# A change to a kernel

A Trainium2 kernel in raw Bass. Each change is traced through the code before it is run; then its result is given, and at the end why.

## The inputs

From the reference program:

~~~python
D_MODEL = 1024
BATCH = 1
SEQ = 256
DEPTH = 2
DEC_BATCH = 1
DEC_SEQ = 32
PAST_LEN = 256
CHUNK = 64
Q_BLOCK = 128
N_A_LAYERS = DEPTH // 2
N_B_LAYERS = DEPTH - N_A_LAYERS
MLA_HEADS = 12
QK_NOPE_DIM = 64
QK_ROPE_DIM = 32
V_HEAD_DIM = 64
Q_LORA = 384
KV_LORA = 256
ROPE_BASE = 10000.0
DIFF_HEADS = 6
DIFF_DIM = 64
MEM_LEN = 256
MEM_HEADS = 4
MEM_DIM = 64
MEM_WIDTH = MEM_HEADS * MEM_DIM
MAIN_WIDTH = MLA_HEADS * V_HEAD_DIM
MIX_WIDTH = MAIN_WIDTH + MEM_WIDTH
A_IN = Q_LORA + KV_LORA + QK_ROPE_DIM + MEM_WIDTH
B_Q = DIFF_HEADS * 2 * DIFF_DIM
B_IN = B_Q + MEM_WIDTH
B_V = DIFF_HEADS * 2 * DIFF_DIM
NUM_BUCKETS = 32
MAX_DISTANCE = 128
N_EXPERTS = 16
N_GROUPS = 4
EXPERTS_PER_GROUP = N_EXPERTS // N_GROUPS
TOP_K = 2
D_EXPERT = 512
DN_ALPHA = (2 * DEPTH) ** 0.25
DN_BETA = (8 * DEPTH) ** -0.25
EPS = 1e-6
kernel_name = 'yoco_mla_diffattn_grouped_moe_stream_step'
~~~

The reference program's inputs, by name, type and shape:

~~~text
x_prompt: float32 [1, 256, 1024]
x_sample: float32 [1, 32, 1024]
cache_mla_ckv: float32 [1, 1, 256, 256]
cache_mla_kpe: float32 [1, 1, 256, 32]
cache_diff_k: float32 [1, 256, 6, 2, 64]
cache_diff_v: float32 [1, 256, 6, 128]
cache_mem_k: float32 [2, 1, 256, 4, 64]
cache_mem_v: float32 [2, 1, 256, 4, 64]
mem_prompt: float32 [1, 256, 1024]
w_in_a: float32 [1, 1024, 928]
q_norm_g: float32 [1, 384]
kv_norm_g: float32 [1, 256]
w_uq: float32 [1, 384, 1152]
w_ukv: float32 [1, 256, 1536]
w_in_b: float32 [1, 1024, 1024]
w_kv_shared: float32 [1024, 1536]
lambda_q1: float32 [1, 64]
lambda_k1: float32 [1, 64]
lambda_q2: float32 [1, 64]
lambda_k2: float32 [1, 64]
diff_norm_g: float32 [1, 128]
rel_bias: float32 [32, 6]
w_mem_kv: float32 [2, 1024, 512]
w_out: float32 [2, 1024, 1024]
ln1_g: float32 [2, 1024]
ln1_b: float32 [2, 1024]
ln2_g: float32 [2, 1024]
ln2_b: float32 [2, 1024]
router_w: float32 [1024, 16]
router_bias: float32 [16]
expert_w_gate: float32 [2, 16, 1024, 512]
expert_w_up: float32 [2, 16, 1024, 512]
expert_w_down: float32 [2, 16, 512, 1024]
~~~

## The kernel

This version passes the check below. Parts that the changes do not touch are left out, as marked.

~~~python
import math
from contextlib import ExitStack
import numpy as np
import concourse.bass as bass
from concourse import mybir
F32 = mybir.dt.float32
I32 = mybir.dt.int32
BF16 = mybir.dt.bfloat16
U32 = mybir.dt.uint32
ALU = mybir.AluOpType
ACT = mybir.ActivationFunctionType
AX = mybir.AxisListType
D = 1024
SEQ, DEC, PAST, MEM = 256, 32, 256, 256
# ... lines 15 to 18 left out
P = 128
KC = D // P
AH, NOPE, ROPE, VD = 12, 64, 32, 64
QKD = NOPE + ROPE
QL, KVL = 384, 256
BH, BD = 6, 64
BQ = BH * 2 * BD
# ... lines 26 to 39 left out
EPS = 1e-6
MASKED = -1e30
LAM_INIT = 0.8 - 0.6 * math.exp(-0.3 * 1)
# ... lines 43 to 56 left out
def shape_constants():
    c = np.zeros((P, CONST_W), np.float32)
    def put(name, rows, value):
        a, n = CONST[name]
        c[rows, a:a + n] = value
# ... lines 62 to 69 left out
    scale = np.float32(QKD ** -0.5)
    put("rotq", slice(0, NOPE), scale)
    put("rotq", slice(NOPE, QKD), scale * np.concatenate([cos.T, cos.T]))
    put("rotq", slice(QKD, P), scale * np.concatenate([-sin.T, sin.T]))
# ... lines 74 to 83 left out
    large = 8 + sum((n >= edge).astype(int) for edge in (12, 16, 23, 32, 46, 64, 91))
    bucket = np.where(d > 0, 16, 0) + np.where(n < 8, n, large)
    return c, (bucket[None, :] == np.arange(32)[:, None]).astype(np.float32)
def encoder_step(nc, ins, outs):
    ctx = ExitStack()
    with ctx:
        def sem(name):
            return ctx.enter_context(nc.semaphore(name))
# ... lines 92 to 108 left out
        ring = [base.cut(SLOT) for _ in range(6)]
# ... lines 110 to 116 left out
        g_diff = base.cut(2 * BD)
        eps_col = base.cut(1)
        lam_rows = base.cut(4, BD)
        lam_s = base.cut(8)
        map_coef = base.cut(1)
        bn = base.cut(3, 12)
# ... lines 123 to 132 left out
        def cst(name, rows=slice(0, P)):
            a, n = CONST[name]
            return const[rows, a:a + n]
# ... lines 136 to 138 left out
        mix = za.cut(3, D)
# ... lines 140 to 165 left out
        kd_feat = zb.cut(BH, NK)
        qd_feat = zb.cut(BH, NT)
        qm1_feat = zb.cut(2, NT)
        bias_p = zb.cut(BH, 384)
# ... lines 170 to 179 left out
        head_ss = zb.cut(3, BH)
        zt = Region(ckv_at - 4 * NT, ckv_at)
        rel_tab, onehot, bias_row = zt.cut(BH), zt.cut(BIAS_W), zt.cut(BIAS_W)
# ... lines 183 to 234 left out
        bias_dram = nc.dram_tensor("bias_rows", (BH, BIAS_ROWS, BIAS_W), F32, kind="Internal").ap()
# ... lines 236 to 239 left out
        bias_out = sem("bias_out"); bias_p_in = sem("bias_p_in"); diff_in = sem("diff_in"); mem1_in = sem("mem1_in")
        smem_in = sem("smem_in")
        ln_in = sem("ln_in")
        x_cleared = sem("x_cleared"); raw_cleared = sem("raw_cleared")
        presets = sem("presets"); r_cleared = sem("r_cleared")
        w_in = {n: sem("w_" + n) for n in ("mem0", "mem1", "ina", "uq", "ukv", "out0", "kvs0", "kvs1", "kvs2", "inb", "out1")}
        up_in = [sem(f"up_in{b}") for b in range(3)]
        dn_in = [sem(f"dn_in{j}") for j in range(3)]
        proj_ready = sem("proj_ready")
        evac = {"a": sem("evac_act"), "v": sem("evac_dve")}
        act_own = sem("act_own"); dve_own = sem("dve_own"); pool_own = sem("pool_own")
        kv_done = sem("kv_done")
        kpe_ready = sem("kpe_ready"); kpe_spread = sem("kpe_spread")
        cq_ready = sem("cq_ready"); kv_root = sem("kv_root")
        wq_ready = sem("wq_ready")
        scores_ready = sem("scores_ready"); stats_ready = sem("stats_ready"); exp_done = sem("exp_done")
# ... lines 256 to 262 stand in the diff
        pick_ready = sem("pick_ready"); starts_ready = sem("starts_ready")
        logits_ready = sem("logits_ready")
        logits_taken = sem("logits_taken")
        sort_ready = sem("sort_ready"); x_sorted = sem("x_sorted"); rows_in = sem("rows_in")
        tail_ready = sem("tail_ready")
        packed = sem("packed"); first_turned = sem("first_turned")
        first_taken = {"a": sem("first_taken_act"), "v": sem("first_taken_dve")}
        rows_turned = sem("rows_turned"); rows_taken = {"a": sem("rows_taken_act"), "v": sem("rows_taken_dve")}
        xg_ready = sem("xg_ready"); up_done = sem("up_done"); sig_ready = sem("sig_ready"); h_ready = sem("h_ready")
        ht_ready = sem("ht_ready"); ht_copied = sem("ht_copied"); down_done = sem("down_done"); y_copied = sem("y_copied")
        y_stored = [sem(f"y_stored{j}") for j in range(2)]
        back_in = [sem(f"back_in{t}") for t in range(3)]
        pair_ready = sem("pair_ready"); pair_turned = sem("pair_turned"); pair_taken = sem("pair_taken")
        pair_copied = sem("pair_copied"); part_ready = sem("part_ready"); tile_ready = sem("tile_ready")
        OV = ("ov_w", "ov_xg", "ov_gu", "ov_sig", "ov_h", "ov_ht", "ov_htc", "ov_y", "ov_yc", "ov_st", "ov_dve")
        ov = [{n: sem(f"{n}_{l}") for n in OV} for l in range(DEPTH)]
        out_mem = sem("out_mem"); out_kv = sem("out_kv"); out_dk = sem("out_dk"); out_y = sem("out_y")
        RING0, RING = 5, 3
        diff_jobs = [n + str(h) for h in range(BH) for n in ("qd", "kt")]
        diff_jobs = diff_jobs[0:6] + ["qm0"] + diff_jobs[6:8] + ["kts"] + diff_jobs[8:] + ["qm1"]
        stages = [
            ("memx", "av" * 2), ("x0", "vavav"), ("bias", "v"), ("memkv", "av"), ("memt0", "av"),
# ... lines 285 to 295 left out
            job0[name] = len(order)
            order += who
            for n in range(job0[name], len(order)):
                job_bank.append(6 + n % 2 if name in diff_jobs else RING0 if name == "kvs" else RING0 + n % RING)
        def emptied(n):
            return evac[order[n]], order[:n + 1].count(order[n])
        def ring_bank(n):
            return bank[job_bank[n]]
        def bank_free(n):
            m = max((i for i in range(n) if job_bank[i] == job_bank[n]), default=None)
            return None if m is None else emptied(m)
        def mine(name, who):
            a = job0[name]
            s = dict(stages)[name]
            return [(k, a + k) for k in range(len(s)) if s[k] == who]
        def job_end(name):
            return job0[name] + len(dict(stages)[name])
        steps = [[("mp", h) for h in range(MH)] + [("ms", 0)]
                 + [s for g in range(3) for s in [("ap", 4 * g + k) for k in range(4)] + [("as", g)]],
                 [("dp", 0), ("dp", 1), ("dp", 2), ("mp", 0), ("dp", 3), ("ds", 0), ("mp", 1), ("dp", 4), ("dp", 5), ("ds", 1),
                  ("ds", 2), ("mp", 2), ("mp", 3), ("ms", 0)]]
        beside = {0: ("qd0", "kt0"), 1: ("qd1", "kt1"), 2: ("qd2", "kt2"), 3: ("qm0",), 4: ("qd3", "kt3", "kts"),
                  6: ("qd4", "kt4"), 7: ("qd5", "kt5"), 9: ("qm1",)}
        SEGS = {"mp": [(0, 256), (256, 512)], "ap": [(0, 128), (128, 384)], "dp": [(0, 128), (128, 384)]}
        BLOCKS = {"mp": [(0, 0, 0), (0, 1, 128), (1, 0, 256), (1, 1, 384)],
                  "ap": [(0, 0, 0), (1, 0, 128), (1, 1, 256)], "dp": [(0, 0, 0), (1, 0, 128), (1, 1, 256)]}
        NS = [len(s) for s in steps]
        def s_bank(l, n, m=0):
            return bank[(0, 1, 4)[n % 3] if l == 0 else ((0, 1), (4, 5))[m][n % 2]]
        WARM = ([128] * 6, [0] * 6)
        T_LAG, O_LAG = 2, 3
        w_mem = [ring[i][:, :].rearrange("p (k f) -> p k f", k=KC) for i in (0, 2)]
        mem_in1 = ring[3][:, 0:2 * D].rearrange("p (t d) -> p t d", t=2)
        mem_feat1 = ring[3][:, 2 * D:4 * D].rearrange("p (k m) -> p k m", k=KC)
        w_ina = [ring[2 + i][:, 0:4 * A_IN].rearrange("p (k f) -> p k f", k=4) for i in range(2)]
        w_uq = ring[4][:, 0:3 * AH * QKD].rearrange("p (k f) -> p k f", k=3)
        w_q = arena[:, 0:3 * AH * P].rearrange("p (k h f) -> p k h f", k=3, h=AH)
        w_ukv = ring[5][:, 0:2 * AH * 128].rearrange("p (k f) -> p k f", k=2)
        w_out = [ring[2 + i][:, :].rearrange("p (k f) -> p k f", k=4) for i in range(2)]
        w_kvs = [ring[i][:, :].rearrange("p (k f) -> p k f", k=KC) for i in (5, 2, 3)]
        w_inb = [ring[i][:, :].rearrange("p (k f) -> p k f", k=4) for i in (0, 1)]
        gu = [arena[:, 2 * j * SLOT:2 * (j + 1) * SLOT].rearrange("p (u k f) -> p u k f", u=2, k=KC) for j in range(2)]
# ... lines 338 to 341 left out
        def stores(l, e):
            return sum(stored(m) for m in range(l)) + e // 2 + 1
        def stored(l):
            return NE // 2 - PAIR[l]
        def copied(l, e):
            return sum(2 * stored(m) for m in range(l)) + e + 1
        def pairs(l):
            return sum(PAIR[:l])
# ... lines 350 to 375 left out
        class Own:
# ... lines 377 to 383 left out
            def settle(self):
                self.eng.wait_ge(*self.last)
        @block.sync
        def _(sp):
# ... lines 388 to 408 left out
            sp.dma_start(g_diff, ins["diff_norm_g"][0].partition_broadcast(P)).then_inc(small_in, 16)
# ... lines 410 to 424 left out
            def load_up(l, e, buffer, s):
                for u, name in enumerate(("expert_w_gate", "expert_w_up")):
                    src = ins[name][l][bass.ds(e, 1)].rearrange("o (p k) f -> (o p) k f", k=KC)
                    sp.dma_start(buffer[:, u], src).then_inc(s, 16)
            def load_down(l, e, j, s):
                src = ins["expert_w_down"][l].rearrange("e (h p c) n -> e p h c n", h=2, c=2)
                for h in range(2):
                    sp.dma_start(dn[j][:, h], src[bass.ds(e, 1), :, h].rearrange("o p c n -> (o p) c n")).then_inc(s, 16)
            def experts(l, before_gu0, before_down, before_gu1):
# ... lines 434 to 442 left out
                sp.wait_ge(o_ready, sum(NS[:l + 1]))
# ... lines 444 to 495 left out
            def skewed(first_query, heads, rows, cols):
                a = BIAS_D0 - first_query
                v = flat[heads, a:a + P * (BIAS_W - 1)].rearrange("h (q w) -> q h w", w=BIAS_W - 1)
                return v[0:rows, :, 0:cols]
            sp.dma_start(bias_p[:, :, 0:P], skewed(0, slice(0, BH), P, P)).then_inc(bias_p_in, 16)
            sp.dma_start(bias_p[:, :, P:3 * P], skewed(P, slice(0, BH), P, 2 * P)).then_inc(bias_p_in, 16)
            for j in range(4):
                sp.dma_start(bias_s[32 * j:32 * j + 32], skewed(SEQ, slice(j // 2, BH, 2), DEC, NSK)).then_inc(bias_p_in, 16)
# ... lines 504 to 533 left out
        def _(pe):
# ... lines 535 to 561 left out
            def attention(l):
                s0 = sum(NS[:l])
                def scores(n):
                    kind, h = steps[l][n]
                    if l == 0 and n >= 3:
                        pe.wait_ge(exp_done, s0 + n - 2)
                    if l == 1 and n >= 2:
                        pe.wait_ge(stats_ready if steps[1][n - 2][0] in ("dp", "ds") else exp_done, s0 + n - 1)
                    b = s_bank(l, n)
                    if kind in ("mp", "ms"):
                        q, kt = (qm_feat, mem_kt) if l == 0 else (qm1_feat, mem_kt1)
                    if kind == "mp" and l == 1:
                        for n_ in (job0["memt1"], job0["memt1"] + 1, job0[f"qm{h // 2}"]):
                            pe.wait_ge(*emptied(n_))
                    if kind == "mp":
# ... lines 577 to 580 left out
                    elif kind == "ms":
# ... lines 582 to 597 left out
                    elif kind == "dp":
# ... lines 599 to 608 left out
                    elif kind == "ds":
                        if h == 0:
                            pe.wait_ge(*emptied(job0["kts"]))
                        for j in range(4):
                            m, hd = j % 2, 2 * h + j // 2
                            last = mm(b[32 * j:32 * j + 32, 0:NSK], qd_feat[64 * m:64 * m + 64, hd, SEQ:NT],
                                      kd_feat[64 * m:64 * m + 64, hd, SAMPLE_KEY:NK], start=True, stop=True,
                                      tile_position=(64 * m, 32 * j))
                    last.then_inc(scores_ready, 1)
                def turn(n):
                    kind, h = steps[l][n]
# ... lines 620 to 632 left out
                    else:
                        nk = MEM if kind == "ms" else NSK
# ... lines 635 to 638 left out
                def values(n):
                    kind, h = steps[l][n]
# ... lines 641 to 646 left out
                    w = {"mp": MD, "ap": VD, "dp": 2 * BD}.get(kind)
                    if kind in BLOCKS:
                        v = mv if kind == "mp" else v_all
# ... lines 650 to 654 left out
                    elif kind == "ds":
# ... lines 656 to 663 left out
                    else:
                        nk, v, c0, h0 = (MEM, smv, 0, 0) if kind == "ms" else (NSK, v_all, 2, 4 * h)
# ... lines 666 to 676 left out
                for n in range(NS[l] + O_LAG):
                    if l == 0 and n < NS[0] and n >= 5 and (n - 5) % 5 == 0:
                        keys_queries((n - 5) // 5)
                    if n < NS[l]:
# ... lines 681 to 684 left out
                    if 0 <= n - T_LAG < NS[l]:
                        turn(n - T_LAG)
                    if n >= O_LAG:
                        values(n - O_LAG)
# ... lines 689 to 706 left out
            def queries_keys(name):
                b = fill(name)
                if name == "kts":
                    pe.wait_ge(*emptied(job0["kvs"]))
                    for h in range(BH):
                        last = tr(b[:, DEC * h:DEC * h + DEC], k_new[0:DEC, 2, P * h:P * h + P], ident[0:DEC, 0:DEC])
                elif name[0] == "q":
                    c = int(name[2]) + (BH if name[1] == "m" else 0)
# ... lines 715 to 904 left out
            b = fill("bias")
            mm(b[0:BH, 0:BIAS_W], rel_tab[0:32, :], onehot[0:32, :], start=True, stop=True).then_inc(proj_ready, 1)
# ... lines 907 to 991 left out
            to_features("mixt0", mix, mix_ready, 0)
# ... lines 993 to 1036 left out
            to_features("mixt1", mix, mix_ready, 3)
# ... lines 1038 to 1043 left out
        def _(ac):
# ... lines 1045 to 1075 left out
            for k, b in jobs("ckv"):
# ... lines 1077 to 1083 left out
                own.settle()
                own(f(kv_sq[0:n, :], ckv_raw[0:n, k, 0:KVL], ACT.Square, accum_out=row_sum[0:n, 0, k:k + 1]))
                own.settle()
            own(f(row_sum[:, 1, 0:3], row_sum[:, 0, 0:3], ACT.Sqrt, bias=eps_col, scale=1.0 / KVL), kv_root)
# ... lines 1088 to 1092 left out
            for k, b in jobs("cqss"):
                out_of(f(cq_rstd, b[:, 0:NT], ACT.Sqrt, bias=eps_col, scale=1.0 / QL))
# ... lines 1095 to 1099 left out
            def attention(l):
                s0 = sum(NS[:l])
                def exps(n):
                    kind, h = steps[l][n]
# ... lines 1104 to 1108 left out
                    if kind in ("mp", "ap"):
                        for i, (a, z) in enumerate(SEGS[kind]):
                            last = f(p[:, a:z], b[:, a:z], ACT.Exp, bias=neg_max[:, n % 3, i:i + 1],
                                     accum_out=row_sum[:, n % 3, i:i + 1])
                            if i == 0:
                                own(last)
                    elif kind == "dp":
                        for m in range(2):
                            for i, (a, z) in enumerate(SEGS[kind]):
                                c = 2 * i + m
                                last = f(prob1[:, n % 3, m, a:z], prob1[:, n % 3, m, a:z], ACT.Exp,
                                         bias=neg_max[:, n % 3, c:c + 1], accum_out=row_sum[:, n % 3, c:c + 1])
                                if (m, i) != (1, 1):
                                    own(last)
                    else:
                        nk = MEM if kind == "ms" else NSK
                        src = p[:, 0:nk] if kind == "ds" else b[:, 0:nk]
                        last = f(p[:, 0:nk], src, ACT.Exp, bias=neg_max[:, n % 3, 0:1],
                                 accum_out=row_sum[:, n % 3, 0:1])
                    own(last, exp_done)
                def turned(n):
                    kind, h = steps[l][n]
                    ac.wait_ge(pt_ready, s0 + n + 1)
                    pt = (prob_t if l == 0 else prob1_t)[:, n % 2, :]
                    w = {"mp": 512, "ap": 384, "dp": 384}.get(kind, 2 * P)
                    last = nc.scalar.copy(pt[:, 0:w], bank[2][:, 0:w])
                    if kind in ("as", "ds"):
                        own(last)
                        last = nc.scalar.copy(pt[0:DEC, 2 * P:3 * P], bank[2][0:DEC, 2 * P:3 * P])
                    own(last, pt_copied)
                def squares(n):
                    kind, h = steps[l][n]
                    if kind == "dp":
                        ac.wait_ge(o_ready, s0 + n + 1)
                        for t in range(2):
                            own(nc.scalar.mul(mix[:, t, P * h:P * h + P], bank[3][:, P * t:P * t + P],
                                              row_inv[:, n % 3, 2 * t:2 * t + 1]), o_copied if t else None)
                    ac.wait_ge(o_copied, s0 + n + 1)
# ... lines 1147 to 1153 stand in the diff
                            dst = qd_feat if name[1] == "d" else qm1_feat
                            out_of(nc.scalar.mul(dst[:, int(name[2]), :], b[:, 0:NT], BD ** -0.5))
                if l == 1:
                    new_queries(0)
                for n in range(NS[l] + O_LAG):
                    if l == 0 and n < NS[0] and n >= 5 and (n - 5) % 5 == 0:
                        keys_queries((n - 5) // 5)
                    if l == 1 and n < NS[l]:
                        exps(n)
                        new_queries(n + 1)
                    if 0 <= n - T_LAG < NS[l]:
                        turned(n - T_LAG)
                    if l == 0 and n < NS[l]:
                        exps(n)
                    if n >= O_LAG and steps[l][n - O_LAG][0] in ("dp", "ds"):
                        squares(n - O_LAG)
            def keys_queries(g):
                for k, b in jobs(f"kq{g}"):
                    own(nc.scalar.copy(k_feat[0:NOPE, g % 2, k, 0:NK // 2], b[0:NOPE, 0:NK // 2]))
                    out_of(nc.scalar.copy(k_feat[0:NOPE, g % 2, k + 1, 0:NK // 2], b[NOPE:P, 0:NK // 2]))
            def root(n, t):
                ac.wait_ge(var_ready, ln_at(n, t))
                own(f(rstd[:, t, :], mean_var[:, t, 1:2], ACT.Sqrt, bias=eps_col, scale=1.0), var_root)
            def new_kv(t):
                for c, b in jobs(f"kvs{t}"):
                    moves = kvs_moves(t, c, b)
                    if c:
                        ac.wait_ge(ln_done, 6)
                    for d, s in moves[:-1]:
                        own(nc.scalar.copy(d, s))
                    out_of(nc.scalar.copy(*moves[-1]))
            def act_expert(j):
                return f(act[:, j, :], bank[j][:, 0:256], ACT.Exp, scale=-1.0)
            def fill_xg(j, at):
                at = ac.value_load(starts[0:1, at], min_val=0, max_val=PACK)
                return nc.scalar.copy(xg[:, j], xs[:, bass.ds(at, CAP), :].rearrange("p s k -> p k s"))
            def experts(l):
# ... lines 1191 to 1238 left out
                with ac.If(more > 0):
# ... lines 1240 to 1242 left out
                    with ac.Fori(0, NE) as e:
                        with ac.Fori(0, PASSES - 1) as q:
                            n = (PASSES - 1) * e + q
                            fill_xg(0, bass.ds(NE * q + NE + e, 1)).then_inc(o["ov_xg"], 1)
# ... lines 1247 to 1251 left out
                            for c in range(2):
                                ac.dma_start(y_dram[bass.ds(CAP * e + ROWS * q + ROWS, CAP), 512 * c:512 * c + 512],
                                             y_out[64 * c:64 * c + 64, 0, :]).then_inc(o["ov_st"], 16)
                            ac.wait_ge(o["ov_st"], 32 * n + 32)
            def after_attention(l):
# ... lines 1257 to 1266 left out
                own(f(r_exp[:, 0:2 * NE], bank[0][:, 0:2 * NE], ACT.Exp, scale=-1.0))
                own(f(r_exp[0:DEC, 2 * NE:3 * NE], bank[0][0:DEC, 2 * NE:3 * NE], ACT.Exp, scale=-1.0), logits_taken)
# ... lines 1269 to 1272 left out
                for t in range(3):
                    if l == 0 and t == 1:
                        copies("x2a", feat_dst)
                    root(2 * l + 1, t)
                    if l == 0 and t < 2:
                        k, b = next(memkv1)
                        own(nc.scalar.copy(mem_raw1[:, 0, k, :], b[:, 0:MW]))
                        out_of(nc.scalar.copy(mem_v1[:, k, :], b[:, MW:2 * MW]))
            attention(0)
            after_attention(0)
            new_kv(0)
            copies("x2b", lambda k, b: feat_dst(k + 2, b))
            new_kv(1)
            for k, b in jobs("memt1"):
                out_of(nc.scalar.copy(mem_kt1[:, k].rearrange("p c m -> p (c m)"), b[:, :]))
            copies("x2c", lambda k, b: feat_dst(k + 4, b))
# ... lines 1289 to 1296 stand in the diff
            own = Own(ve, dve_own)
            V = nc.vector
            tt, ts, stt, red = V.tensor_tensor, V.tensor_scalar, V.scalar_tensor_tensor, V.tensor_reduce
            def step(ins, s=None):
                own(ins, s)
                own.settle()
            def jobs(name):
                for k, n in mine(name, "v"):
                    ve.wait_ge(proj_ready, n + 1)
                    yield k, ring_bank(n)
            def out_of(ins):
                own(ins, evac["v"])
            def copies(name, dst):
                for k, b in jobs(name):
                    d, s = dst(k, b)
                    out_of(V.tensor_copy(d, s))
# ... lines 1313 to 1325 left out
            copies("bias", lambda k, b: (bias_row[0:BH, :], b[0:BH, 0:BIAS_W]))
            copies("memkv", lambda k, b: (mem_k0[:, k, :], b[:, :]))
            ve.wait_ge(evac["a"], order[:job0["memkv"] + 1].count("a"))
            own.settle()
# ... lines 1330 to 1332 left out
            for i in range(2):
                step(tt(lam_rows[:, 2 * i, :], lam_rows[:, 2 * i, :], lam_rows[:, 2 * i + 1, :], ALU.mult))
                step(red(lam_s[:, i:i + 1], lam_rows[:, 2 * i, :], AX.X, ALU.add), lam_sum if i else None)
# ... lines 1336 to 1338 left out
            step(V.reciprocal(row_sum[:, 1, 0:3], row_sum[:, 1, 0:3]))
            for t in range(3):
                own(stt(ckv_new[:, t, 0:KVL], ckv_raw[:, t, 0:KVL], row_sum[:, 1, t:t + 1], g_kv, ALU.mult, ALU.mult))
# ... lines 1342 to 1349 left out
            step(tt(ckv_new[:, :, KVL + 16:KVL + 32], rope_t[:, 0], rope_t[:, 1], ALU.add), kv_done)
# ... lines 1351 to 1362 left out
            step(V.reciprocal(cq_rstd, cq_rstd))
            for c in range(3):
                step(stt(cq_feat[:, c, :], cq_feat[:, c, :], g_q[:, c:c + 1], cq_rstd, ALU.mult, ALU.mult),
# ... lines 1366 to 1375 left out
            step(ts(lam_s[:, 5:6], lam_s[:, 4:5], LAM_INIT, -1.0, ALU.add, ALU.mult))
# ... lines 1377 to 1385 left out
            def attention(l):
                s0 = sum(NS[:l])
                def stats(n):
                    kind, h = steps[l][n]
# ... lines 1390 to 1394 left out
                    if kind in ("ap", "mp"):
# ... lines 1396 to 1398 left out
                    elif kind == "dp":
                        ve.wait_ge(pt_ready, s0 + n - 2)
                        for m in range(2):
                            own(tt(prob1[:, n % 3, m, :], s_bank(l, n, m)[:, 0:384], bias_p[:, h, :], ALU.add))
                        own.settle()
                        for i, (a, z) in enumerate(SEGS[kind]):
                            own(red(nm[:, 2 * i:2 * i + 2], prob1[:, n % 3, :, a:z], AX.X, ALU.max, negate=True),
                                stats_ready if i else None)
                    elif kind == "ds":
                        ve.wait_ge(pt_ready, s0 + n - 2)
                        p = prob1[:, n % 3].rearrange("p a b -> p (a b)")[:, 0:NSK]
                        step(tt(p, b[:, 0:NSK], bias_s[:, h, :], ALU.add))
                        own(red(nm[:, 0:1], p, AX.X, ALU.max, negate=True), stats_ready)
                    else:
                        nk = MEM if kind == "ms" else NSK
                        own(red(nm[:, 0:1], b[:, 0:nk], AX.X, ALU.max, negate=True), stats_ready)
                def post(n):
                    kind, h = steps[l][n]
                    own.settle()
                    ve.wait_ge(exp_done, s0 + n + 1)
                    if n >= 3 and steps[l][n - 3][0] == "dp":
                        ve.wait_ge(o_copied, s0 + n - 2)
                    rs, ri = row_sum[:, n % 3, :], row_inv[:, n % 3, :]
                    if kind in ("mp", "ap"):
                        own(V.reciprocal(ri[:, 0:2], rs[:, 0:2]), probs_ready)
                        return
                    p = prob[:, n % 2, :] if l == 0 else prob1[:, n % 3].rearrange("p a b -> p (a b)")
                    if kind == "dp":
                        step(V.reciprocal(ri[:, 0:4], rs[:, 0:4]))
                        step(stt(ri[:, 1:4:2], ri[:, 1:4:2], lam_s[:, 5:6], rs[:, 0:4:2], ALU.mult, ALU.mult))
                        for i, (a, z) in enumerate(SEGS[kind]):
                            own(stt(prob1[:, n % 3, 0, a:z], prob1[:, n % 3, 1, a:z], ri[:, 2 * i + 1:2 * i + 2],
                                    prob1[:, n % 3, 0, a:z], ALU.mult, ALU.add), probs_ready if i else None)
                        return
                    nk = MEM if kind == "ms" else NSK
                    step(V.reciprocal(ri[:, 0:1], rs[:, 0:1]))
# ... lines 1435 to 1440 stand in the diff
                        return
                    ve.wait_ge(o_ready, s0 + n + 1)
                    b = bank[3]
                    if kind in ("mp", "ap"):
                        c = (MAIN if kind == "mp" else 0) + 64 * h
                        own(tt(mix[:, 0:2, c:c + 64], b[:, 0:P].rearrange("p (q d) -> p q d", q=2),
                               row_inv[:, n % 3, 0:2].unsqueeze(2).broadcast_to([P, 2, 64]), ALU.mult), o_copied)
                    elif kind == "ds":
                        for j in range(2):
                            own(V.tensor_copy(mix[0:DEC, 2, 256 * h + P * j:256 * h + P * (j + 1)],
                                              b[DEC * j:DEC * (j + 1), 0:P]), o_copied if j else None)
                    else:
                        c = MAIN if kind == "ms" else 256 * h
                        for j in range(4):
                            own(V.tensor_copy(mix[0:DEC, 2, c + 64 * j:c + 64 * (j + 1)], b[DEC * j:DEC * (j + 1), 0:64]),
                                o_copied if j == 3 else None)
                def new_keys(n):
                    for name in beside.get(n, ()):
                        for k, b in jobs(name):
                            if name == "kts":
                                out_of(V.tensor_copy(kd_feat[:, :, 512:NK],
                                                     b[:, 0:BH * DEC].rearrange("p (h n) -> p h n", n=DEC)))
                            else:
                                out_of(V.tensor_copy(kd_feat[:, int(name[2]), 0:512], b[:, :]))
                if l == 0:
                    ve.wait_ge(out_mem, 32)
                else:
                    new_keys(0)
                for n in range(NS[l] + O_LAG):
                    if l == 0 and n < NS[0] and n >= 5 and (n - 5) % 5 == 0:
                        if n == 5:
                            ve.wait_ge(kpe_spread, 1)
                            ve.wait_ge(bias_out, 16)
                        keys_queries((n - 5) // 5)
                    if n < NS[l]:
                        stats(n)
                    if 1 <= n <= NS[l]:
                        post(n - 1)
                    if l == 1:
# ... lines 1480 to 1485 stand in the diff
                    for d, s in moves[:-1]:
                        own(V.tensor_copy(d, s))
                    out_of(V.tensor_copy(*moves[-1]))
            def ln_half(t, c):
                own(V.bn_stats(bn[:, t, 6 * c:6 * c + 6], x_tok[:, t, 512 * c:512 * c + 512]))
            def ln_stats(n, t):
                own.settle()
                step(V.bn_aggr(mean_var[:, t, :], bn[:, t, :]), var_ready)
                x = x_tok[:, t, :]
                ve.wait_ge(ln_in, 32 * (n + 1))
                own(stt(x, x, mean_var[:, t, 0:1], (ln1_par, ln2_par)[n % 2][:, 0, :], ALU.subtract, ALU.mult))
            def ln_finish(n, t):
                ve.wait_ge(var_root, ln_at(n, t))
                step(V.reciprocal(rstd[:, t, :], rstd[:, t, :]))
                x = x_tok[:, t, :]
                own(stt(x, x, rstd[:, t, :], (ln1_par, ln2_par)[n % 2][:, 1, :], ALU.mult, ALU.add), ln_done)
            def route(l):
                for_rows = lambda v: v.rearrange("p (g e) -> p g e", e=EPG)
                ve.wait_ge(logits_taken, l + 1)
                step(ts(score, r_exp, 1.0, None, ALU.add))
                step(V.reciprocal(score, score))
                step(tt(biased.rearrange("p (t e) -> p t e", e=NE), score.rearrange("p (t e) -> p t e", e=NE),
                        router_b.unsqueeze(1).broadcast_to([P, 3, NE]), ALU.add))
                def ranks(src, n, g, e, out):
# ... lines 1510 to 1516 left out
                    step(tt(g, g, e, ALU.add))
                    step(red(out.rearrange("p (g i) -> p g i", i=4), g4, AX.X, ALU.add))
                ranks(biased, 12, gt, eq, rank)
                step(stt(best, rank, 2.0, biased, ALU.is_lt, ALU.mult))
                step(red(gsum, for_rows(best), AX.X, ALU.add))
                ranks(gsum, 3, ggt, geq, gsel)
                step(ts(gsel, gsel, 0.5, None, ALU.is_lt))
                for s in range(2):
                    own(stt(for_rows(sel[:, s, :]), for_rows(rank), float(s), gsel.unsqueeze(2).broadcast_to([P, 12, 4]),
                            ALU.is_equal, ALU.mult))
                own.settle()
                step(tt(sel_any, sel[:, 0, :], sel[:, 1, :], ALU.add), sel_ready)
                def chosen(src, out):
                    step(tt(picked, src.unsqueeze(1).broadcast_to([P, 2, 3 * NE]), sel, ALU.mult))
                    step(red(out, picked.rearrange("p s (t e) -> p s t e", e=NE), AX.X, ALU.add))
                chosen(score, w_ab)
                step(tt(w_sum, w_ab[:, 0, :], w_ab[:, 1, :], ALU.add))
                step(V.reciprocal(w_sum, w_sum))
# ... lines 1535 to 1540 left out
                own.settle()
                for t, (a, n) in enumerate(TOKS):
                    for e in range(2):
                        c = NE * t + e
                        own(ts(pick[0:n, t, CAP * e:CAP * (e + 1)], cst("iota")[0:n, 0:CAP], counts[0:n, c:c + 1],
                               sel_any[0:n, c:c + 1], ALU.is_equal, ALU.mult), pick_ready if (t, e) == (2, 1) else None)
                total = counts[:, 3 * NE:4 * NE]
                step(V.tensor_tensor_scan(incl, ones[:, 0:NE], total, 0.0, ALU.mult, ALU.add))
                step(tt(first, incl, total, ALU.subtract))
                for w, base_ in ((1, cst("rowbase")), (0, first)):
                    own(tt(where[:, w, :].rearrange("p (t e) -> p t e", e=NE),
                           counts[:, 0:3 * NE].rearrange("p (t e) -> p t e", e=NE),
                           base_.unsqueeze(1).broadcast_to([P, 3, NE]), ALU.add))
                own.settle()
# ... lines 1555 to 1560 left out
                for q in range(PASSES):
                    step(ts(starts[0:1, NE * q:NE * (q + 1)], first[0:1, :], float(CAP * q), float(PACK), ALU.add, ALU.min))
                step(red(fullest[0:1, :], total[0:1, :], AX.X, ALU.max))
                for q in range(1, PASSES):
                    step(ts(picked[:, 0, :], counts[:, 0:3 * NE], float(CAP * q), float(ROWS - CAP), ALU.is_ge, ALU.mult))
                    step(tt(where[:, 1, :], where[:, 1, :], picked[:, 0, :], ALU.add))
                chosen(where[:, 1, :], row_ab)
                step(V.tensor_copy(out_row[:, :], row_ab[:, :, :].rearrange("p s t -> p (s t)")))
                own(ts(flag[:, :], fullest[0:1, :], float(CAP), None, ALU.is_gt), starts_ready)
            def hidden(j, s, n, signal):
                ts(act[:, j, :], act[:, j, :], 1.0, None, ALU.add).then_inc(s, 1)
                ve.wait_ge(s, n + 1)
                V.reciprocal(act[:, j, :], act[:, j, :]).then_inc(s, 1)
# ... lines 1574 to 1579 left out
            def experts(l):
                def form(e):
                    a = act[:, e % 2, :]
                    ve.wait_ge(sig_ready, NE * l + e + 1)
                    step(ts(a, a, 1.0, None, ALU.add))
                    step(V.reciprocal(a, a))
# ... lines 1586 to 1590 left out
                def pair_weights():
                    own(ts(pair_row, row_ab, float(-PAIR_ROW), None, ALU.add))
                    step(ts(pair_keep, row_ab, float(PAIR_ROW), None, ALU.is_ge))
                    step(stt(pair_keep, row_ab, float(ROWS), pair_keep, ALU.is_lt, ALU.mult))
                    step(ts(pair_keep, pair_keep, -1.0, 1.0, ALU.mult, ALU.add))
# ... lines 1596 to 1598 left out
                    for t, (a, n) in enumerate(TOKS):
                        own(ts(pair_hot[0:n, t, :], cst("iota")[0:n], pair_row[0:n, 0, t:t + 1], gates[0:n, 0, t:t + 1],
                               ALU.is_equal, ALU.mult))
                        step(ts(pair_tmp[0:n], cst("iota")[0:n], pair_row[0:n, 1, t:t + 1], gates[0:n, 1, t:t + 1],
                                ALU.is_equal, ALU.mult))
                        step(tt(pair_hot[0:n, t, :], pair_hot[0:n, t, :], pair_tmp[0:n], ALU.add),
# ... lines 1605 to 1613 left out
                for e in range(3, NE):
# ... lines 1615 to 1621 left out
                    if e == NE - 2:
                        ve.wait_ge(x_sorted, 96 * (l + 1))
                        for t in range(3):
                            own(ts(x_tok[:, t, :], x_tok[:, t, :], ALPHA, None, ALU.mult))
# ... lines 1626 to 1637 left out
            def after_attention(l):
# ... lines 1639 to 1641 left out
                for k, b in jobs(f"outs{l}"):
                    for c in range(4):
                        x = x_tok[0:DEC, 2, D // 4 * c:D // 4 * (c + 1)]
                        own(stt(x, x, ALPHA, b[DEC * c:DEC * (c + 1), 0:D // 4], ALU.mult, ALU.add),
                            evac["v"] if c == 3 else None)
                own.settle()
# ... lines 1648 to 1651 left out
                for t in range(2):
                    for c, b in jobs(f"out{'ab'[t]}{l}"):
                        x = x_tok[:, t, 512 * c:512 * c + 512]
                        out_of(stt(x, x, ALPHA, b[:, :], ALU.mult, ALU.add))
                        own.settle()
# ... lines 1657 to 1662 left out
                own.settle()
                if l == 0 and not PAIR[0]:
                    copies("memx1", mem_dst(mem_feat1))
                def combine(t):
                    n = TOKS[t][1]
                    if PAIR[l]:
                        ve.wait_ge(tile_ready, 3 * pairs(l) + t + 1)
                        sums = [sum_bank(t, c)[0:n, :] for c in range(2)]
                        for c in range(2):
                            own(V.bn_stats(bn[0:n, t, 6 * c:6 * c + 6], sums[c]))
                        own.settle()
                        step(V.bn_aggr(mean_var[0:n, t, :], bn[0:n, t, :]), var_ready)
                        ve.wait_ge(ln_in, 32 * (2 * l + 2))
                        for c in range(2):
                            own(stt(x_tok[0:n, t, 512 * c:512 * c + 512], sums[c], mean_var[0:n, t, 0:1],
# ... lines 1678 to 1680 left out
                    for s in range(2):
                        step(stt(x_tok[0:n, t, :], back[0:n, s, t, :], gates[0:n, s, t:t + 1], x_tok[0:n, t, :],
                                 ALU.mult, ALU.add))
# ... lines 1684 to 1686 left out
                if PAIR[l]:
                    for t in range(3):
                        n = TOKS[t][1]
                        ve.wait_ge(back_in[t], 32 * (l + 1))
                        for s in range(2):
                            step(stt(x_tok[0:n, t, :], back[0:n, s, t, :], pair_gate[0:n, s, t:t + 1], x_tok[0:n, t, :],
                                     ALU.mult, ALU.add), part_ready if s else None)
# ... lines 1694 to 1702 left out
            for t in range(3):
                step(V.memset(bn[:, t, 0:1], 0.0), mix_ready)
            after_attention(0)
            new_kv(0)
            copies("x2b", lambda k, b: feat_dst(k + 2, b))
            new_kv(1)
            for k, b in jobs("memt1"):
                out_of(V.tensor_copy(mem_kt1[:, k].rearrange("p c m -> p (c m)"), b[:, :]))
            for k, b in jobs("kvs"):
                for c in range(3):
                    for j in range(4):
                        at = 4 * P * c + P * j
                        dst = k_new[0:DEC, 2, at:at + P] if at < BQ else v_all[0:DEC, 4, at - BQ:at - BQ + P]
                        own(V.tensor_copy(dst, b[DEC * j:DEC * (j + 1), P * c:P * (c + 1)]),
                            evac["v"] if (c, j) == (2, 3) else None)
            ve.wait_ge(bias_p_in, 96)
# ... lines 1719 to 1733 stand in the diff
            own = Own(po, pool_own)
            G = nc.gpsimd
            own(G.memset(x_tok[:, 2, :], 0.0), x_cleared)
            own(G.memset(eps_col, EPS), raw_cleared)
            own(G.memset(ckv_raw[:, 2, :], 0.0), raw_cleared)
            for c, w, name in ((0, KVL, "ckv"), (KVL, ROPE, "kpe")):
                po.dma_start(ckv_past[:, :, c:c + w],
                             ins["cache_mla_" + name][0, 0].rearrange("(t p) f -> p t f", p=P)).then_inc(cache_in, 16)
            po.wait_ge(*emptied(job0["bias"]))
            po.dma_start(bias_dram, bias_row[0:BH, :].unsqueeze(1).broadcast_to([BH, BIAS_ROWS, BIAS_W])).then_inc(bias_out, 16)
            po.wait_ge(w_in["uq"], 16)
            po.wait_ge(proj_ready, job_end("memkv"))
            heads = w_uq.rearrange("p k (h f) -> p k h f", h=AH)
            half = ROPE // 2
            for dst, src in ((slice(0, QKD), slice(0, QKD)), (slice(QKD, QKD + half), slice(NOPE + half, QKD)),
                             (slice(QKD + half, P), slice(NOPE, NOPE + half))):
                own(G.tensor_copy(w_q[:, :, :, dst], heads[:, :, :, src]), wq_ready)
            own.settle()
            po.wait_ge(*emptied(job0["kpet"] + 1))
            for g in range(2):
                for hh in range(4):
                    if (g, hh) != (0, 0):
                        own(G.tensor_copy(k_feat[NOPE:P, g, hh, :], k_feat[NOPE:P, 0, 0, :]),
                            kpe_spread if (g, hh) == (1, 3) else None)
            def ln_load(par, g, b, l):
                for i, name in enumerate((g, b)):
                    po.dma_start(par[:, i, :], ins[name][l].partition_broadcast(P)).then_inc(ln_in, 16)
            def layer(l):
                po.wait_ge(o_ready, sum(NS[:l + 1]))
                ln_load(ln1_par, "ln1_g", "ln1_b", l)
                po.wait_ge(ln_done, 6 * l + 3)
                po.wait_ge(sort_ready, l + 1)
                for t, (a, n) in enumerate(TOKS):
                    for s in range(2):
                        c = 3 * s + t
                        po.indirect_dma_start(x_dram[:, :], bass.IndirectOffsetOnAxis(sort_row[0:n, c:c + 1], axis=0),
                                              x_tok[0:n, t, :], None).then_inc(x_sorted, 16)
                po.wait_ge(x_sorted, 96 * (l + 1))
                po.dma_start(x_rows[:, 0:4, :], x_dram[0:4 * P, :].rearrange("(b p) d -> p b d", p=P)).then_inc(rows_in, 16)
                po.dma_start(x_rows[0:PACK - 4 * P, 4, :], x_dram[4 * P:PACK, :]).then_inc(rows_in, 16)
                po.wait_ge(rows_turned, TURNS * (l + 1))
                own(G.memset(xs[:, PACK:XGW, :], 0.0), tail_ready)
                po.wait_ge(starts_ready, l + 1)
                more = po.value_load(flag[0:1, 0:1], min_val=0, max_val=1)
                if PAIR[l]:
                    po.wait_ge(pair_ready, pairs(l) + 1)
                def bring_back(rows):
                    for t, (a, n) in enumerate(TOKS):
                        for s in range(2):
                            c = 3 * s + t
                            po.indirect_dma_start(back[0:n, s, t, :], None, y_dram[0:rows, :],
                                                  bass.IndirectOffsetOnAxis(out_row[0:n, c:c + 1], axis=0)).then_inc(back_in[t], 16)
                with po.If(more < 1):
                    po.wait_ge(xg_ready, (NE - 2) * (l + 1))
                    ln_load(ln2_par, "ln2_g", "ln2_b", l)
                    for j in range(2):
                        po.wait_ge(y_stored[j], 32 * stores(l, 2 * stored(l) - 1))
                    bring_back(PAIR_ROW if PAIR[l] else ROWS)
                with po.If(more > 0):
                    po.wait_ge(ov[l]["ov_st"], 32 * NE * (PASSES - 1))
# ... lines 1794 to 1799 stand in the diff
        "lambda_q1", "lambda_k1", "lambda_q2", "lambda_k2", "diff_norm_g", "rel_bias", "w_mem_kv", "w_out", "ln1_g",
        "ln1_b", "ln2_g", "ln2_b", "router_w", "router_bias", "expert_w_gate", "expert_w_up", "expert_w_down"]
_OUTS = [("y_prompt", (1, SEQ, D)), ("y_sample", (1, DEC, D)),
         ("new_mla_ckv_prompt", (1, 1, SEQ, KVL)), ("new_mla_kpe_prompt", (1, 1, SEQ, ROPE)),
         ("new_diff_k_prompt", (1, SEQ, BH, 2, BD)), ("new_diff_v_prompt", (1, SEQ, BH, 2 * BD)),
         ("new_mem_k_prompt", (DEPTH, 1, MEM, MH, MD)), ("new_mem_v_prompt", (DEPTH, 1, MEM, MH, MD)),
         ("new_mla_ckv_sample", (1, 1, DEC, KVL)), ("new_mla_kpe_sample", (1, 1, DEC, ROPE)),
         ("new_diff_k_sample", (1, DEC, BH, 2, BD)), ("new_diff_v_sample", (1, DEC, BH, 2 * BD))]
def kernel(**inputs):
    import concourse.bacc as bacc
    from concourse.bass_utils import run_bass_kernel_spmd
    nc = bacc.Bacc("TRN2", target_bir_lowering=False, num_devices=1)
    constants, onehot = shape_constants()
    arrays = {name: np.ascontiguousarray(inputs[name]) for name in _INS}
    arrays.update(constants=constants, bucket_onehot=onehot)
    arrays = {f"in_{name}": a for name, a in arrays.items()}
# ... lines 1816 to 1820 left out
    return tuple(r.results[0][f"out_{name}"] for name, _ in _OUTS)
~~~

## The check

Each version is built for the chip and then run in the instruction-level simulator with its race detector on. The run must end, and the outputs must be finite and agree with the reference within bounds. A version can fail by a data race, a semaphore race, a deadlock, NaN or inf, wrong values, a read of memory that it has not written, or a refusal by the build. The simulator fills memory that was never written with NaN and refuses most reads of bytes that still belong to an earlier tile.

## Change 1, to the kernel above

~~~diff
--- before.py
+++ after.py
@@ -256,7 +256,7 @@
         probs_ready = sem("probs_ready"); pt_ready = sem("pt_ready"); pt_copied = sem("pt_copied")
         o_ready = sem("o_ready"); o_copied = sem("o_copied")
         lam_sum = sem("lam_sum"); lam_exp = sem("lam_exp")
-        ss_ready = sem("ss_ready"); ss_root = sem("ss_root"); mix_ready = sem("mix_ready")
+        ss_ready = sem("ss_ready"); ss_done = sem("ss_done"); head_scaled = sem("head_scaled"); mix_ready = sem("mix_ready")
         var_ready = sem("var_ready"); var_root = sem("var_root")
         ln_done = sem("ln_done")
         r_expd = sem("r_expd"); sel_ready = sem("sel_ready")
@@ -1147,7 +1147,7 @@
                     for rows, t, hd in ([(P, 0, h), (P, 1, h)] if kind == "dp" else [(DEC, 2, 2 * h), (DEC, 2, 2 * h + 1)]):
                         own.settle()
                         own(f(sq_tmp[0:rows, :], mix[0:rows, t, P * hd:P * hd + P], ACT.Square,
-                              accum_out=head_ss[0:rows, t, hd:hd + 1]))
+                              accum_out=head_ss[0:rows, t, hd:hd + 1]), ss_done)
                 def new_queries(n):
                     for name in beside.get(n, ()):
                         for k, b in jobs(name):
@@ -1289,8 +1289,6 @@
             ac.wait_ge(out_mem, 64)
             ac.wait_ge(ss_ready, 1)
             attention(1)
-            own.settle()
-            own(f(head_ss[:, :, :], head_ss[:, :, :], ACT.Sqrt, bias=eps_col, scale=1.0 / (2 * BD)), ss_root)
             after_attention(1)
         @block.vector
         def _(ve):
@@ -1435,6 +1433,16 @@
                     if kind == "ds":
                         step(tt(ri[:, 0:1], ri[:, 0:1], map_coef, ALU.mult))
                     own(ts(p[:, 0:nk], p[:, 0:nk], ri[:, 0:1], None, ALU.mult), probs_ready)
+                def head_norm(n):
+                    kind, h = steps[l][n]
+                    ve.wait_ge(head_scaled, sum(k in ("dp", "ds") for k, _ in steps[1][:n + 1]))
+                    own.settle()
+                    rows, ts_, heads = (P, (0, 1), (h,)) if kind == "dp" else (DEC, (2,), (2 * h, 2 * h + 1))
+                    for t in ts_:
+                        for hd in heads:
+                            ss = head_ss[0:rows, t, hd:hd + 1]
+                            m = mix[0:rows, t, P * hd:P * hd + P]
+                            own(stt(m, m, ss, g_diff[0:rows], ALU.mult, ALU.mult))
                 def outputs(n):
                     kind, h = steps[l][n]
                     if kind == "dp":
@@ -1480,6 +1488,8 @@
                         new_keys(n + 1)
                     if n >= O_LAG:
                         outputs(n - O_LAG)
+                    if l == 1 and n > O_LAG and steps[1][n - O_LAG - 1][0] in ("dp", "ds"):
+                        head_norm(n - O_LAG - 1)
             def new_kv(t):
                 for c, b in jobs(f"kvs{t}"):
                     moves = kvs_moves(t, c, b)
@@ -1719,15 +1729,11 @@
             for c in (CHUNK, 384 - CHUNK):
                 step(V.memset(bias_p[0:CHUNK, :, c:c + CHUNK], MASKED))
             own(V.memset(mix[:, 2, 0:MAIN], 0.0))
+            own(ts(g_diff, g_diff, (1.0 - LAM_INIT) * (2 * BD) ** 0.5, None, ALU.mult))
             step(V.memset(head_ss, 1.0), ss_ready)
             attention(1)
-            ve.wait_ge(ss_root, 1)
-            step(V.reciprocal(head_ss, head_ss))
-            step(ts(head_ss, head_ss, 1.0 - LAM_INIT, None, ALU.mult))
             for t in range(3):
-                for h in range(BH):
-                    m = mix[:, t, P * h:P * h + P]
-                    own(stt(m, m, head_ss[:, t, h:h + 1], g_diff, ALU.mult, ALU.mult), mix_ready if h == BH - 1 else None)
+                step(V.memset(bn[:, t, 0:1], 0.0), mix_ready)
             after_attention(1)
         @block.gpsimd
         def _(po):
@@ -1794,6 +1800,13 @@
                     ln_load(ln2_par, "ln2_g", "ln2_b", l)
                     bring_back(PASSES * ROWS)
             layer(0)
+            n = 0
+            for kind, h in steps[1]:
+                if kind in ("dp", "ds"):
+                    n += 1
+                    po.wait_ge(ss_done, 2 * n)
+                    ss = head_ss[:, 0:2, h] if kind == "dp" else head_ss[0:DEC, 2, 2 * h:2 * h + 2]
+                    own(G.tensor_scalar(ss, ss, 2 * BD * EPS, -0.5, ALU.add, ALU.pow), head_scaled)
             layer(1)
 _INS = ["x_prompt", "x_sample", "cache_mla_ckv", "cache_mla_kpe", "cache_diff_k", "cache_diff_v", "cache_mem_k",
         "cache_mem_v", "mem_prompt", "w_in_a", "q_norm_g", "kv_norm_g", "w_uq", "w_ukv", "w_in_b", "w_kv_shared",
~~~

### Trace

1. The diff, hunk by hunk.
 - Semaphores: `ss_root` goes; `ss_done` and `head_scaled` come.
 - ScalarE `squares`: each Square on `head_ss` now signals `ss_done`.
 - ScalarE tail: the whole-tile Sqrt of `head_ss` and its settle go.
 - VectorE: new `head_norm(n)` multiplies slices of `mix` by `head_ss` and `g_diff`.
 - VectorE loop: `head_norm(n - O_LAG - 1)` follows `outputs(n - O_LAG)`.
 - VectorE around `attention(1)`: `g_diff` is scaled in place; the reciprocal, scaling and 18 multiplies go; three memsets of `bn[:, t, 0:1]` signal `mix_ready`.
 - GpSimd: between `layer(0)` and `layer(1)`, nine `tensor_scalar` ops with add and pow on `head_ss` signal `head_scaled`.

2. Arithmetic. The old factor was (1-LAM_INIT) / sqrt(ss/128 + EPS), since 2*BD = 128. The new one is (ss + 128*EPS)^-0.5, times (1-LAM_INIT)*sqrt(128) folded into `g_diff`. Since sqrt(128)/sqrt(ss + 128*EPS) = 1/sqrt(ss/128 + EPS), both agree. The base is at least 1.28e-4, so pow meets no zero and no negative. Values match.

3. Counts. Steps of layer 1 by index: 0,1,2 dp0-2; 3 mp; 4 dp3; 5 ds0; 6 mp; 7 dp4; 8 dp5; 9 ds1; 10 ds2; 11,12 mp; 13 ms. `squares` runs two Squares for dp (t = 0, 1) and two for ds (heads 2h, 2h+1), so `ss_done` gains 2 per step. GpSimd waits 2, 4, ..., 18; ScalarE delivers 18. `head_scaled` reaches 9. `head_norm(0)` waits 1, `head_norm(5)` waits 5 (indices 0,1,2,4,5), and `head_norm(10)` waits 9. Each semaphore has one incrementing engine, and no added line clears one, so no foreign increment can meet a wait.

4. Are all steps normalised? NS[1] = 14, so n runs 0..16. The guard `n > O_LAG` starts at n = 4 with index 0; n = 16 gives index 12. Index 13 is never reached, but it is `("ms", 0)`, which needs no norm. Index 10 (ds2) runs at n = 14. Heads 0..5 of t = 0, 1 come from dp0-5, and heads 0..5 of t = 2 from ds0-2. Each is multiplied once.

5. Can the new chain deadlock? Take n = 8: VectorE has run stats(8), post(7), new_keys(9), outputs(5), then `head_norm(4)` waits `head_scaled >= 4`. GpSimd needs `ss_done >= 8`, from ScalarE's `squares(4)` in its iteration 7. Before that ScalarE needs stats_ready of step 7, `turned(5)` and o_copied of step 4. VectorE supplied stats(7), post(5) and its part of o_copied in iterations up to 7; dp steps' o_copied comes from ScalarE itself. The PE work behind these is scores(7), turn(5), values(4), which need stats and probabilities no later than VectorE has given. At n = 4, `head_norm(0)` asks for `squares(0)` in ScalarE iteration 3: `turned(1)`, stats(3) and keys for step 4 are all behind VectorE. At n = 14, `squares(10)` lies in iteration 13, needing `turned(11)` and stats(13), both supplied. No cycle.

6. Does GpSimd arrive? `layer(0)` waits on layer 0 work only, and its branch bodies finish before the new loop. `layer(1)` begins by waiting for `o_ready` of the whole layer 1; the new ops come before it. Is any layer 1 attention wait fed by `layer(1)`? The printed layer starts with ln loads whose consumer, `ln_in`, is after attention. No cycle.

7. Ordering on `head_ss`. VectorE memsets to 1.0 and signals `ss_ready`; ScalarE waits for it before attention(1). Square accumulates into a cell, `ss_done` marks completion, GpSimd rewrites that cell, `head_scaled` marks it, VectorE reads it. For dp, `head_ss[:, 0:2, h]` is cells h of rows t = 0 and 1, six elements apart. Meanwhile ScalarE may be writing cell h+1 of t = 0, between those two addresses but not the same bytes. The exact footprints are disjoint. Whether the detector tracks strides exactly is not printed; a conflict by bytes does not exist. For ds, `[0:DEC, 2, 2h:2h+2]` holds exactly the two squared cells.

8. GpSimd neighbours. Nine successive ops have no settle between them. The Trainium skill's GPSIMD page warns that consecutive Pool instructions do not synchronise the Q7 cores. Does one read what another wrote? Each touches its own cells, on the same partitions it reads, so nothing is carried from one to the next. Operands are SBUF fp32 with immediates, no PSUM. The Trainium skill does not say whether pow is refused on this engine; nothing printed forbids it.

9. Ordering on `mix`. For dp, ScalarE writes both t slices and squares them, and only then signals. `head_norm` multiplies after Pool's signal, so ScalarE's reads are over. For ds, VectorE writes, `o_copied` is awaited by ScalarE before squaring, and the same chain orders VectorE's own read-back; `own.settle()` stands there as well. In-place operands have equal access patterns. Concurrent squares of later steps touch other columns: P*h for dp, t = 2 for ds. The mp and ms outputs lie in columns from MAIN.

10. The old code scaled all 128 rows of t = 2; now only DEC rows. Rows 32..127 of columns 0..MAIN are zero from `V.memset(mix[:, 2, 0:MAIN], 0.0)`, and zero times anything finite was zero. No change.

11. `g_diff` is loaded under `small_in` by the sync queue, long before layer 1. The VectorE wait on `small_in` is in left-out lines; the old last use rested on the same wait, but much later. By the new position VectorE has finished layer 0, which used `g_kv` and `g_q`; the exact count waited there is left out. The write precedes `step(V.memset(head_ss, 1.0), ss_ready)`, which settles after it, so `head_norm` sees the scaled gain. It is scaled once and no other printed reader exists.

12. What did the removed `ss_root` wait also order? It placed all ScalarE attention(1) work before `mix_ready`. ScalarE's last op there is `turned(13)`, in iteration 15; PE values(13) follow its copies, and VectorE's `outputs(13)` waits for that o_ready. `squares(10)` is covered by `head_scaled >= 9`. The cover remains.

13. `mix_ready`. Layer 1 consumers start from base 3 in `to_features("mixt1", mix, mix_ready, 3)`. Three memsets take it from 3 to 6, each after every VectorE write of `mix` in strict FIFO order, the form that layer 0 prints. Is `bn` live? Its readers, `bn_aggr`, are stepped, and `ln_half` rewrites its columns later. No clash.

14. Names: `ts_` leaves the function `ts` intact; `n`, `kind`, `h` in the GpSimd body do not capture a variable that `layer` reads, since it binds its own. `head_norm` closes over `l`. One semaphore more in total is small.

15. Weighing. Values, counts, last trip, cross-engine order and removed waits all close. The riskiest new access is VectorE's in-place multiply of `mix` with a Pool-written scalar, closed by `ve.wait_ge(head_scaled, ...)` behind `po.wait_ge(ss_done, 2 * n)`. Remaining doubt is the builder's view of pow on GpSimd, and the strided footprint. The forecast is a pass.

Verdict before the run: it passes the check (chance of passing: 85 in 100).

### Result

The version was refused by the build.

~~~text
AssertionError: tensor_scalar on nc.gpsimd: op0=add and op1=pow must each be one of bypass, add, subtract, mult, max, min, is_equal, is_gt, is_ge, is_le, is_lt, the Pool engine's TENSOR_SCALAR op set (neuron-cc: NCC_IXCG966 "Instruction engine check failed (Pool)"; a bit-vector op pair is a Vector-engine-only form there, NCC_IBIR766). not_equal and the bit-vector ops run on nc.vector.tensor_scalar; divide, pow, mod and abs_max on neither engine's tensor_scalar
  line 1832, in kernel: encoder_step(nc, ins, outs)
  line 1738, in encoder_step: @block.gpsimd
  line 1809, in _: own(G.tensor_scalar(ss, ss, 2 * BD * EPS, -0.5, ALU.add, ALU.pow), head_scaled)
~~~

## Trying a fix

The build stops at `own(G.tensor_scalar(ss, ss, 2 * BD * EPS, -0.5, ALU.add, ALU.pow), head_scaled)`. The message lists the Pool op set: op0=add is in it, op1=pow is not, and no `tensor_scalar` on either engine takes pow. The new GpSimd loop set this off. A repair must supply the inverse root per head without pow in a `tensor_scalar`. The Pool set holds neither a root nor a division, so the work must leave that engine. ScalarE already took this root with `eps_col` and scale 1/(2*BD), and VectorE took the reciprocal. Both now act on each cell: Sqrt settles behind its Square and signals `ss_done`, two per step; `head_norm` waits for twice its step count. As the scale divides by 2*BD, `g_diff` keeps only 1 - LAM_INIT.

~~~diff
--- before.py
+++ after.py
@@ -257,5 +257,5 @@
         o_ready = sem("o_ready"); o_copied = sem("o_copied")
         lam_sum = sem("lam_sum"); lam_exp = sem("lam_exp")
-        ss_ready = sem("ss_ready"); ss_done = sem("ss_done"); head_scaled = sem("head_scaled"); mix_ready = sem("mix_ready")
+        ss_ready = sem("ss_ready"); ss_done = sem("ss_done"); mix_ready = sem("mix_ready")
         var_ready = sem("var_ready"); var_root = sem("var_root")
         ln_done = sem("ln_done")
@@ -1148,5 +1148,8 @@
                         own.settle()
                         own(f(sq_tmp[0:rows, :], mix[0:rows, t, P * hd:P * hd + P], ACT.Square,
-                              accum_out=head_ss[0:rows, t, hd:hd + 1]), ss_done)
+                              accum_out=head_ss[0:rows, t, hd:hd + 1]))
+                        own.settle()
+                        own(f(head_ss[0:rows, t, hd:hd + 1], head_ss[0:rows, t, hd:hd + 1], ACT.Sqrt,
+                              bias=eps_col[0:rows, :], scale=1.0 / (2 * BD)), ss_done)
                 def new_queries(n):
                     for name in beside.get(n, ()):
@@ -1436,5 +1439,5 @@
                 def head_norm(n):
                     kind, h = steps[l][n]
-                    ve.wait_ge(head_scaled, sum(k in ("dp", "ds") for k, _ in steps[1][:n + 1]))
+                    ve.wait_ge(ss_done, 2 * sum(k in ("dp", "ds") for k, _ in steps[1][:n + 1]))
                     own.settle()
                     rows, ts_, heads = (P, (0, 1), (h,)) if kind == "dp" else (DEC, (2,), (2 * h, 2 * h + 1))
@@ -1442,4 +1445,5 @@
                         for hd in heads:
                             ss = head_ss[0:rows, t, hd:hd + 1]
+                            step(V.reciprocal(ss, ss))
                             m = mix[0:rows, t, P * hd:P * hd + P]
                             own(stt(m, m, ss, g_diff[0:rows], ALU.mult, ALU.mult))
@@ -1730,5 +1734,5 @@
                 step(V.memset(bias_p[0:CHUNK, :, c:c + CHUNK], MASKED))
             own(V.memset(mix[:, 2, 0:MAIN], 0.0))
-            own(ts(g_diff, g_diff, (1.0 - LAM_INIT) * (2 * BD) ** 0.5, None, ALU.mult))
+            own(ts(g_diff, g_diff, 1.0 - LAM_INIT, None, ALU.mult))
             step(V.memset(head_ss, 1.0), ss_ready)
             attention(1)
@@ -1801,11 +1805,4 @@
                     bring_back(PASSES * ROWS)
             layer(0)
-            n = 0
-            for kind, h in steps[1]:
-                if kind in ("dp", "ds"):
-                    n += 1
-                    po.wait_ge(ss_done, 2 * n)
-                    ss = head_ss[:, 0:2, h] if kind == "dp" else head_ss[0:DEC, 2, 2 * h:2 * h + 2]
-                    own(G.tensor_scalar(ss, ss, 2 * BD * EPS, -0.5, ALU.add, ALU.pow), head_scaled)
             layer(1)
 _INS = ["x_prompt", "x_sample", "cache_mla_ckv", "cache_mla_kpe", "cache_diff_k", "cache_diff_v", "cache_mem_k",
~~~

No pow is left, and Sqrt and reciprocal are forms the earlier kernel used on the same tile. ScalarE delivers 18 counts of `ss_done` and VectorE asks for 2 up to 18, each available one ScalarE iteration before it is needed. Single cells remove the strided footprint. New risks are the sliced `eps_col` bias and the left-out rules of `Own`; the early write of `g_diff` and other faults hidden by the refusal also remain. They weigh less than the closed chain. Chance of passing: 85 in 100.

The patched version passed the check.

The run confirms that the refusal is gone and that `head_norm` per step passes the check; the patched version was not run on a chip. The patch cures the fault but gives up GpSimd's share and adds a Sqrt and a reciprocal per cell. "the work must leave that engine" goes too far: the message limits `tensor_scalar` and names no other Pool instruction. No run tested the six edits apart.

## Why change 1 failed

The rule comes from the assertion: each op of a `tensor_scalar` pair must be in the set of the engine that issues it. It is raised while the `@block.gpsimd` body is traced, at the first pass for `("dp", 0)`, so no wait, count or value is tested. Before the change the root was `ACT.Sqrt` followed by `V.reciprocal`, and the printed GpSimd compute calls were only `G.memset` and `G.tensor_copy`.

On a chip. The build refuses this version, so no program exists and nothing reaches a chip.

The trace in hindsight. Step 8 went wrong. It quoted no rule for the two ops and closed the legality of pow with "nothing printed forbids it". Step 15 named the doubt again and still forecast a pass.

The printed code gave grounds for suspicion: `ALU.pow` stands in no printed line of the kernel before this diff, while `rstd` and `cq_rstd` pair `ACT.Sqrt` with `V.reciprocal`. The Trainium skill's page "ScalarE: Activation LUTs" advises against the engine's own `Rsqrt` for accuracy and forms it from a Sqrt and a VectorE reciprocal.

The counts of steps 3 and 4 hold: 18 for `ss_done`, 9 for `head_scaled`, last normalised index 10 within a loop that reaches 12. Step 13 leans on FIFO order for the completion of earlier `mix` writes. The patched version keeps those three memsets and passed the check, which says nothing of their order on a chip.

To carry over. When a change moves arithmetic to another engine or brings in an ALU op that the kernel has not used, check each op of the pair against that engine's op set for that instruction first. If no rule is at hand, keep the op as an open risk, since the message shows pow refused in `tensor_scalar` on GpSimd and on VectorE.
